# A change to a kernel

A Trainium2 kernel in raw Bass. Each change is traced through the code before it is run; then its result is given, and at the end why.

## The inputs

From the reference program:

~~~python
D_MODEL = 1024
BATCH = 1
SEQ = 256
DEPTH = 2
GRID_W = 64
CTX_LEN = 256
N_MIXERS = 2
MIXER_ATTN = 0
MIXER_POOL = 1
N_HEADS = 8
HEAD_DIM = 64
V_DIM = 2 * HEAD_DIM
QK_WIDTH = N_HEADS * 2 * HEAD_DIM
V_WIDTH = N_HEADS * V_DIM
ROPE_BASE = 10000.0
ROPE_PAIRS_PER_AXIS = HEAD_DIM // 4
POOL_WINDOWS = (2, 4, 8, 16)
N_POOL_GROUPS = len(POOL_WINDOWS)
POOL_GROUP = D_MODEL // N_POOL_GROUPS
D_FF = -(-8 * D_MODEL // (3 * 256)) * 256
Q_BLOCK = 128
ALPHA = (2.0 * DEPTH) ** 0.25
BETA = (8.0 * DEPTH) ** -0.25
LN_EPS = 1e-5
N_MOD = 6
N_ATTN_LAYERS = (DEPTH + 1) // 2
N_POOL_LAYERS = DEPTH // 2
DEPTH_2 = 1
NORM_EPS = 1e-6
REL_BUCKETS = 32
REL_MAX_DIST = 2048
A_HEADS = 8
A_IDX_HEADS = 4
A_IDX_DIM = 64
A_TOPK_MAX = 256
B_HEADS = 8
B_KV_HEADS = 2
B_GROUP = B_HEADS // B_KV_HEADS
B_CMP_LEN = 32
B_CMP_STRIDE = 16
B_SEL_LEN = 64
B_SEL_TOPK_MAX = 16
B_WINDOW = 512
B_Q_BLOCK = 64
C_GROUPS = ((128, 1), (512, 4), (2048, 16))
C_HEADS_PER_GROUP = 4
C_PAD = 2048
def setup_inputs(seed=0):
    out = dict(first_inputs(seed))
    for name, value in second_inputs(seed + 1).items():
        if name != "x":
            out[name + "_2"] = value
    return out
def setup_inputs(seed=0):
    import zlib
    import numpy as np
    out = dict(_drawn_inputs(seed))
    spreads = {}
    factors = {'b_mod': 4.26,
     'attn_lambda': 8.0,
     'attn_subln_g': 22.889,
     'pool_scale': 20.444,
     'qk_norm_g_2': 3.462}
    for name, (base, spread) in spreads.items():
        noise = np.random.default_rng([zlib.crc32(name.encode()), seed]).standard_normal(out[name].shape)
        drawn = base * np.exp(spread * noise) if base else spread * noise
        out[name] = jnp.asarray(drawn.astype(out[name].dtype))
    for name, factor in factors.items():
        out[name] = (out[name] * factor).astype(out[name].dtype)
    return out
~~~

## The kernel

This version passes the check below. Parts that the changes do not touch are left out, as marked.

~~~python
from contextlib import ExitStack
import numpy as np
import concourse.bass as bass
from concourse import mybir
F32 = mybir.dt.float32
F32R = mybir.dt.float32r
ALU = mybir.AluOpType
ACT = mybir.ActivationFunctionType
AX = mybir.AxisListType.X
P = 128
SEQ = 256
TT = SEQ // P
D = 1024
KC = D // P
NB = 512
# ... lines 16 to 69 left out
def shape_constants():
    t = np.arange(SEQ)
    inv = np.power(np.float32(10000.0), -np.arange(16, dtype=np.float32) / np.float32(16))
    row = np.repeat(np.arange(SEQ // GRID_W, dtype=np.float32), GRID_W)
    col = np.tile(np.arange(GRID_W, dtype=np.float32), SEQ // GRID_W)
    ang = np.concatenate([row[:, None] * inv, col[:, None] * inv], axis=-1).astype(np.float32)
# ... lines 76 to 82 stand in the diff
    cmp_mask = np.where(cend[None, :] <= t[:, None], 0.0, NEG).reshape(TT, P, N_CMP)
    cmp_mask = cmp_mask.transpose(1, 0, 2).reshape(P, -1)
    table = np.concatenate([np.eye(P), rope_cos, causal, cmp_mask], axis=1).astype(np.float32)
    d = SEQ - 1 - np.arange(SROW)
    n = np.maximum(d, 0)
    exact = BUCKETS // 2
    nf = np.maximum(n, 1).astype(np.float32)
    large = exact + (np.log(nf / np.float32(exact)) / np.float32(np.log(MAX_DIST / exact))
                     * np.float32(BUCKETS - exact)).astype(np.int32)
    bucket = np.where(n < exact, n, np.minimum(large, BUCKETS - 1))
    onehot = ((bucket[None, :] == np.arange(BUCKETS)[:, None]) & (d >= 0)).astype(np.float32)
    rowmask = np.zeros((REL_HEADS, SROW), np.float32)
# ... lines 95 to 97 left out
    pool = np.zeros((len(POOL_WINDOWS), SEQ, SEQ), np.float32)
    for g, w in enumerate(POOL_WINDOWS):
        lo, hi = np.clip(t - w // 2, 0, SEQ), np.clip(t + w - w // 2, 0, SEQ)
        inside = (t[:, None] >= lo[None, :]) & (t[:, None] < hi[None, :])
        pool[g] = inside / (hi - lo)[None, :].astype(np.float32) - np.eye(SEQ)
# ... lines 103 to 109 stand in the diff
    out = []
    def add(key, w, kg, chunks, lo, hi, at=None):
        at = kg * PK if at is None else at
        src = w[at * P:(at + chunks) * P, lo:hi].rearrange("(c p) n -> p c n", p=P)
# ... lines 114 to 143 left out
    for kind, nb, br, kg in DENSE:
        key = dense_key(kind, nb, br) + (kg,)
# ... lines 146 to 157 left out
def build(nc, a, out, scratch):
    panels = w_panels(a)
    panel_at = {key: i for i, (key, *_) in enumerate(panels)}
    with ExitStack() as ctx:
        def sb(name, cols, parts=P):
            return ctx.enter_context(nc.sbuf_tensor(name, [parts, cols], F32))
        def sem(name):
            return ctx.enter_context(nc.semaphore(name))
        def v3(ap, a_):
            return ap.rearrange("p (a b) -> p a b", a=a_)
# ... lines 168 to 180 left out
        big = sb("big", 16384)
# ... lines 182 to 186 left out
        y_tok = sb("y_tok", TT * D)[:].rearrange("p (t n) -> p t n", t=TT)
# ... lines 188 to 210 left out
        srow, mod_rows = srow_raw[0:REL_HEADS, :], srow_raw[:, 0:D // 4]
        posT = sb("posT", 32)
        lam = sb("lam", 8)
# ... lines 214 to 220 stand in the diff
        ffT = [v3(p_[:], FC) for p_ in ff_parts]
        whole = v3(big[:, 6144:10240], KC)
        lat_whole = v3(big[:, 6144:6144 + KC * SEQ], KC)
        shift_sums = v3(big[:, 11264:13312], KC)
        pool_m = v3(big[:, 13312:15360], TT * 4)
        pscale = big[:, 15360:16384]
        pooledT = v3(big[:, 2048:4096], KC)
# ... lines 228 to 231 left out
        prob = [aux[:, 9216 + NB * i:9216 + NB * i + NB] for i in range(6)] + \
               [big[:, 10240 + NB * i:10240 + NB * i + NB] for i in range(2)]
        aT = v3(y_tok[:, 1, :], 2)
        o_rows = [y_tok[:, 0, 0:NB], y_tok[:, 0, NB:2 * NB], big[:, 11264:11264 + NB], aT[:, 0, :]]
        z = v3(big[:, 0:TT * ZW], TT)
        ft = v3(big[:, TT * ZW:TT * ZW + 28 * SEQ], 28)
# ... lines 238 to 240 left out
        y_flat = y_tok.rearrange("p t n -> p (t n)")
# ... lines 242 to 263 left out
        colsrc, possrc, oh_sb, rm_sb, rel_sb = (
            big[0:N_COLS, 0:P], big[0:32, 128:256], big[0:32, 256:640], big[0:REL_HEADS, 640:1024],
            big[0:32, 1024:1024 + REL_HEADS])
        lam_in = v3(big[:, 1100:1356], 4)
        lnsrc = big[0:8 * KC, 1356:1356 + P]
        banks_raw = ctx.enter_context(nc.psum_tensor("bank", [P, 8 * NB], F32))
        psum = [banks_raw[:, NB * i:NB * i + NB] for i in range(8)]
        filled = [sem(f"bank_filled{i}") for i in range(8)]
        emptied = [sem(f"bank_emptied{i}") for i in range(8)]
        w_landed = [sem(f"w_landed{i}") for i in range(RING)]
        w_used = sem("w_used")
        w_hi, w_lo, w_lo_mix, h_hi = sem("w_hi_by_act"), sem("w_lo_by_dve"), sem("mix_lo_by_pool"), sem("h_hi_done")
        odd_whole = sem("odd_chunks_whole")
        w_hi_first = sem("w_hi_first_by_dve")
        mod_landed = [sem(f"mod_landed{i}") for i in range(MODS)]
        mod_acc = sem("mod_acc")
        tokens_landed = [sem(f"tokens_landed{q}") for q in range(QUARTERS)]
        w_first_landed = [sem(f"w_first_half_landed{i}") for i in range(RING)]
# ... lines 282 to 287 stand in the diff
        rows_landed, poolm_landed, psc_landed = sem("rows_landed"), sem("pool_m_landed"), sem("pscale_landed")
        srow_done, srow_stored, bias_landed = sem("srow_done"), sem("srow_stored"), sem("bias_landed")
        consts_done, csil_done = sem("consts_done"), sem("csil_done")
        dve_step = sem("dve_step")
        rope_done, x_done, g1_used, g2_used, ln_used = (
            sem("rope_done"), sem("x_done"), sem("g1_used"), sem("g2_used"), sem("ln_rows_used"))
        var_done, rstd_done = sem("var_done"), sem("rstd_done")
        nmax_done, probs_done, o_done = sem("nmax_done"), sem("probs_done"), sem("o_done")
        sq_done, x_gained, mix_done = sem("sq_done"), sem("x_gained"), sem("mix_done")
        x_pooled = sem("x_pool_input")
        ssq_done, y_centred, xn_first = sem("x_squares_done"), sem("y_centred_by_act"), sem("xn_first_tile")
        mean_done = sem("first_tile_mean")
        gate_scaled, pool_w_gated = sem("pool_gate_row"), sem("pool_w_gated")
        xn_done, dup_done, k_normed = sem("xn_done"), sem("dup_done"), sem("k_normed")
        z_sq_used = sem("z_squares_used")
        xc_done, ckd_done = sem("xc_done"), sem("ckd_done")
        rel_used, l_done, exp2_done, p_done = (
            sem("rel_used"), sem("logits_done"), sem("exp2_done"), sem("p_done"))
        cmp_l_done, cmp_exp_done, cmp_p_done, spread_done, v_spread_done = (
            sem("cmp_logits_done"), sem("cmp_exp_done"), sem("cmp_p_done"), sem("spread_done"), sem("v_spread_done"))
        low_copied = sem("low_halves_copied_by_act")
        out_stored = sem("out_stored")
# ... lines 310 to 318 left out
        rest_loads = [
            (lnsrc[0:4 * KC, :], a["ln_g"].rearrange("l k (n p) -> (l k n) p", p=P)),
            (lnsrc[4 * KC:8 * KC, :], a["ln_b"].rearrange("l k (n p) -> (l k n) p", p=P)),
            (possrc, a["nsa_cmp_pos_2"][0].rearrange("v (l j) d -> (v l) (j d)", j=2)),
            (oh_sb, a["const_onehot"]),
            (rm_sb, a["const_rowmask"]),
# ... lines 325 to 330 stand in the diff
                 "dense": (0, 1, 2, 3), "pairs": (2, 3, 5, 6, 0, 1), "pre": (4, 5, 6, 7), "score": (4, 5, 6, 7), "out": (4, 5),
                 "tables": (3,)}
        turn = {name: 0 for name in POOLS}
        def turned(stage, ch):
# ... lines 335 to 337 left out
        def result(eng, key):
            b, n = where[key]
            eng.wait_ge(filled[b], n)
            return psum[b]
        def empties(ins, key):
            ins.then_inc(emptied[where[key][0]], 1)
        def wait_emptied(eng, key):
            b, n = where[key]
            eng.wait_ge(emptied[b], n)
# ... lines 347 to 534 left out
        def _(pe):
            released = [0]
            next_panel = [0]
            def take(key, pool="gemm"):
                b = POOLS[pool][turn[pool] % len(POOLS[pool])]
                turn[pool] += 1
                if uses[b]:
                    pe.wait_ge(emptied[b], uses[b])
                uses[b] += 1
                where[key] = (b, uses[b])
                return psum[b]
            def fills(ins, key):
                ins.then_inc(filled[where[key][0]], 1)
# ... lines 548 to 560 left out
            def mm(o, l, r, start, stop, **kw):
                return nc.tensor.matmul(o, l, r, start=start, stop=stop, **kw)
# ... lines 563 to 695 left out
            def mod_columns_first(n, pool):
# ... lines 697 to 700 left out
                fills(ins, ("modcol", n))
            def mod_sums(comp):
                pe.wait_ge(mod_acc, 2 * turn_of[comp] + 2)
                if mod_is_row(comp):
                    for half in range(2):
                        bank = take(("mod", comp, half), "misc")
                        fills(mm(bank[:, :], ones[:, :], modacc[:, half, :], True, True), ("mod", comp, half))
                elif comp in IN_TWO_STEPS:
                    bank = take(("mod", comp, 0), "misc")
                    for q in range(4):
                        ins = mm(bank[32 * q:32 * q + 32, 0:D // 4], ones[:, 0:32],
                                 modacc_raw[:, q * (D // 4):(q + 1) * (D // 4)], True, True)
                    fills(ins, ("mod", comp, 0))
                else:
                    bank = take(("mod", comp, 0), "misc")
                    for j in range(KC):
                        ins = mm(bank[:, j:j + 1], modacc_raw[:, j * P:(j + 1) * P], ones[:, 0:1], True, True)
                    fills(ins, ("mod", comp, 0))
            def mod_columns(comp):
                wait_emptied(pe, ("mod", comp, 0))
                bank = take(("mod", comp, 1), "misc")
                for s in range(2):
                    ins = mm(bank[:, 4 * s:4 * s + 4], mod_rows[:, s * P:(s + 1) * P], quarter4[:, :], True, True)
                fills(ins, ("mod", comp, 1))
            def x_transposes_by_tile(stage, version, pools, idle):
                keep_busy(*idle)
                for tt in range(TT):
                    for ch in range(KC):
                        if ch % PK == 0:
                            pe.wait_ge(xn_done if tt else xn_first, 2 * version + 1 + ch // PK)
                        key = turned(stage, ch)
                        if tt == 0 and ch % 2 == 0:
                            take(key, pools[ch // PK])
                        part = turned_part(psum[where[key][0]], ch)
                        ins = nc.tensor.transpose(part[:, tt * P:(tt + 1) * P], y_tok[:, tt, ch * P:(ch + 1) * P], ident)
                        if tt == TT - 1 and ch % 2:
                            fills(ins, key)
# ... lines 738 to 744 left out
            def ffn_block_in_pairs(name, nb):
                sides = [(half * 256 + s * P, (name, side, s, nb)) for half, side in enumerate("gu") for s in range(2)]
                def chunks(w, key, lo, kg, cs_):
                    bank = psum[where[key][0]]
                    for c in cs_:
                        mm(bank[:, :], w[0][:, c, lo:lo + P], h_pair[:, kg * PK + c, :],
                           kg == 0 and c == 0, False, skip_group_check=True)
                        ins = mm(bank[:, SEQ:], w[1][:, c, lo:lo + P], hT[0][:, kg * PK + c, :],
                                 False, kg == 1 and c == PK - 1, skip_group_check=True)
                    return ins
                for kg in range(2):
                    w = panel((name + "_in", nb, kg), True, kg == 1)
                    if kg == 0:
                        for part, cs_ in by_half((name + "_in", nb, kg), 0, PK):
                            for lo, key in sides:
                                if part == 0:
                                    take(key, PAIR_POOL[name])
# ... lines 762 to 764 left out
                    else:
                        for lo, key in sides:
                            ins = chunks(w, key, lo, kg, range(PK))
                            fills(ins, key)
# ... lines 769 to 771 left out
            def ffn(name):
                for nb in range(FNB):
# ... lines 774 to 778 left out
                    banks = [take((name, "g", nb), PAIR_POOL[name]), take((name, "u", nb), PAIR_POOL[name])]
                    for kg in range(2):
# ... lines 781 to 786 left out
                        if nb == 0:
                            for c, wx, hx, head, end in sweeps(name + "_h", (name + "_in", nb, kg),
                                                               range(kg * PK, kg * PK + PK),
                                                               lambda c: (turned(name + "_h", c),)):
                                for half in range(2):
                                    for s in range(2):
                                        lo = half * 256 + s * P
                                        ins = mm(banks[half][:, s * 256:s * 256 + 256], w[wx][:, c - kg * PK, lo:lo + P],
                                                 hT[hx][:, c, :], head and kg == 0 and s == 0, end and kg == 1,
                                                 skip_group_check=True)
                                    if end and kg == 1:
                                        fills(ins, (name, "gu"[half], nb))
                        else:
                            for half in range(2):
# ... lines 801 to 803 left out
                                if kg == 1:
                                    fills(ins, (name, "gu"[half], nb))
# ... lines 806 to 809 left out
            def tokens(ch, pool):
                pe.wait_ge(tokens_landed[ch // 2], 32)
                transposes(("pre", ch), [t_[:, tt, ch * P:(ch + 1) * P] for t_ in (y_tok, x_tok) for tt in range(TT)],
                           pool)
            def small_tables():
                pe.wait_ge(rest_landed, 16 * N_REST_LOADS)
                bank = take("tables", "tables")
                nc.tensor.transpose(bank[:, 0:8 * KC], lnsrc, ident[0:8 * KC, 0:8 * KC])
                nc.tensor.transpose(bank[:, 64:96], possrc, ident[0:32, 0:32])
                fills(mm(bank[0:REL_HEADS, 96:96 + SROW], rel_sb, oh_sb, True, True), "tables")
            pe.wait_ge(consts_done, 1)
            for _ in range(18):
                mm(psum[0][:, 0:P], ones[:, :], ones[:, :], True, True)
# ... lines 823 to 832 left out
            def keys(hg, kg, j):
# ... lines 834 to 836 left out
                if kg == 0:
                    take(("K", h), "dense")
                bank = psum[where[("K", h)][0]]
# ... lines 840 to 842 left out
                if kg == 1:
                    fills(ins, ("K", h))
                if j == 3:
                    release(key, ins, ("K", h) if kg == 1 else None)
            def queries(hg, kg, between=None):
                key = ("qkv", hg, kg)
                w = panel(key)
                for pr in range(2):
                    if kg == 0:
                        take(("Q", 2 * hg + pr), "out" if hg == 0 else "dense")
                    bank = psum[where[("Q", 2 * hg + pr)][0]]
# ... lines 854 to 859 left out
                    if kg == 1:
                        fills(ins, ("Q", 2 * hg + pr))
                    if pr == 0 and between is not None:
                        between()
                release(key, ins, ("Q", 2 * hg + 1) if kg == 1 else None)
            def vals(hg, kg, tt):
# ... lines 866 to 868 left out
                if kg == 0:
                    take(("V", hg, tt), "dense")
                bank = psum[where[("V", hg, tt)][0]]
                for c in range(PK):
                    ins = product(bank, token_tile(hcT, kg * PK + c, tt), [x[:, c, :] for x in held["v"]],
                                  kg == 0 and c == 0, kg == 1 and c == PK - 1)
                if kg == 1:
# ... lines 876 to 893 stand in the diff
                             True, True), ("S", u, m))
            def turn_probs(u):
                pe.wait_ge(probs_done, u + 1)
                transposes(("PT", u), [prob[u % 8][:, kb * P:(kb + 1) * P] for kb in range(4)], "misc")
            def values(u):
                hg, qt, j = UNITS0[u]
                h = 4 * hg + j
                if u % 4 == 0:
                    take(("O", u // 4), "out")
# ... lines 903 to 906 left out
                for kb in range(4):
                    ins = mm(o[:, j * P:(j + 1) * P], probs_turned(u)[:, kb * P:(kb + 1) * P],
                             v_tok[:, kb, h * P:(h + 1) * P], kb == 0, kb == 3)
                if u % 4 == 3:
                    fills(ins, ("O", u // 4))
            def keys_quarter(q):
                i, half = opening_panels(q)[0]
                w = [panel_part(i, 0), panel_part(i, 1)]
                for x, y in ((0, 0), (1, 0), (0, 1)):
                    if x:
                        wait_lo(pe, i, half)
                    for ch in (2 * q, 2 * q + 1):
# ... lines 919 to 923 left out
                        for h in range(4):
                            if (ch, x, y) == (0, 0, 0):
                                take(("K", h), "dense")
                            ins = mm(psum[where[("K", h)][0]], w[x][:, ch % PK, h * P:(h + 1) * P], hcT[y][:, ch, :],
                                     (ch, x, y) == (0, 0, 0), (ch, x, y) == (KC - 1, 0, 1))
                            if (ch, x, y) == (KC - 1, 0, 1):
                                fills(ins, ("K", h))
                if half == 0:
                    release_first_half(("qkv", 2, q // 2), ins)
                else:
                    release(("qkv", 2, q // 2), ins, ("K", 3) if q == QUARTERS - 1 else None)
            def queries_quarter(q, between=None):
# ... lines 936 to 939 left out
                for pr in range(2):
                    if q == 0:
                        take(("Q", pr), "out")
                    bank = psum[where[("Q", pr)][0]]
# ... lines 944 to 949 left out
                    if q == QUARTERS - 1:
                        fills(ins, ("Q", pr))
# ... lines 952 to 955 left out
                else:
                    release(("qkv", 0, q // 2), ins, ("Q", 1) if q == QUARTERS - 1 else None)
            def next_tokens(q):
                mod_columns_first(q, "misc")
                for ch in (2 * q, 2 * q + 1):
                    tokens(ch, "misc")
            def first_keys_and_queries():
                keep_busy("dense", 4)
                for q in range(QUARTERS):
                    keys_quarter(q)
                    if q < QUARTERS - 1:
                        mod_rows_first(q + 1, "misc")
                        queries_quarter(q, lambda: next_tokens(q + 1))
# ... lines 969 to 976 stand in the diff
                    if i == 1:
                        mod_sums(2)
                    if i % 2 == 1:
# ... lines 980 to 985 left out
                        mod_sums(3)
                    if i == 7:
                        mod_columns(3)
# ... lines 989 to 1004 stand in the diff
                    scores(8 * hg + u + 1)
                    for i in (u + 2, u + 3):
                        vals(hg, i // 4, i % 4)
# ... lines 1008 to 1021 left out
            def wo_by_sweeps(kg, tts):
                key = ("wo", 0, kg)
                w = held["o", 0] = panel(key, False)
                for wx, hx in ((0, 0), (1, 0)):
                    if wx:
                        wait_lo(pe, panel_at[key])
                    for c in range(PK):
                        if not wx:
                            pe.wait_ge(h_hi, HIGHS_BEFORE["oT"] + 2 * kg + c // 2 + 1)
                        for tt in tts:
                            if kg == 0 and (wx, c) == (0, 0):
                                take(("wo", 0, tt), "dense")
                            mm(psum[where[("wo", 0, tt)][0]], token_tile(hT, kg * PK + c, tt)[0], w[wx][:, c, :],
                               kg == 0 and (wx, c) == (0, 0), False)
                for tt in tts:
                    for c in range(PK):
                        if tt == 0:
                            wait_emptied(pe, ("oT", 2 * kg + c // 2))
                        ins = mm(psum[where[("wo", 0, tt)][0]], token_tile(hT, kg * PK + c, tt)[1], w[0][:, c, :],
                                 False, kg == 1 and c == PK - 1)
                    if kg == 1:
                        fills(ins, ("wo", 0, tt))
                if len(tts) == TT:
                    release(key, ins, ("wo", 0, TT - 1) if kg == 1 else None)
            def wo(nb, kg, tt):
                if tt == 0:
                    held["o", nb] = panel(("wo", nb, kg))
                if kg == 0:
                    take(("wo", nb, tt), "dense")
# ... lines 1051 to 1054 left out
                if kg == 1:
                    fills(ins, ("wo", nb, tt))
# ... lines 1057 to 1075 left out
            o_transposes(1, "misc")
# ... lines 1077 to 1080 left out
            x_transposes_by_tile("ffn0_h", 0, ("out", "misc"), ("misc", 10))
            ffn("ffn0")
            keep_busy("misc", 4)
            pe.wait_ge(poolm_landed, 16)
            for kt in range(TT):
                for ch in range(KC):
                    if ch % PK == 0:
                        pe.wait_ge(xn_done if kt else xn_first, 3 + ch // PK)
                    if kt == 0:
                        take(("pl", ch), "gemm" if ch < len(POOLS["gemm"]) else "misc")
                    bank = psum[where[("pl", ch)][0]]
                    lo, hi = POOL_REACH[kt]
                    ins = mm(bank[:, lo:hi], y_tok[:, kt, ch * P:(ch + 1) * P],
                             pool_m[:, kt * 4 + ch // 2, lo:hi], kt == 0, kt == TT - 1, skip_group_check=True)
                    if kt == TT - 1:
                        fills(ins, ("pl", ch))
            w, = panel(("pool", 0, 0))
            pe.wait_ge(pool_w_gated, 1)
            for tt in range(TT):
                for nb in range(2):
                    for ch in range(PK * nb, PK * nb + PK):
                        wait_emptied(pe, ("pl", ch))
                    bank = take(("poolw", nb, tt))
                    for g in (2 * nb, 2 * nb + 1):
                        for c in range(2):
                            ins = mm(bank[:, (g % 2) * 256:(g % 2) * 256 + 256],
                                     pooledT[:, 2 * g + c, tt * P:(tt + 1) * P], w[:, 2 * g + c, :],
                                     c == 0, c == 1)
                    fills(ins, ("poolw", nb, tt))
            release(("pool", 0, 0), ins, ("poolw", 1, TT - 1))
            x_transposes_by_tile("ffn1_h", 2, ("gemm", "misc"), ("misc", 12))
            ffn("ffn1")
            x_transposes_by_tile("z_h", 3, ("gemm", "misc"), ("misc", 10))
            dense_w = {}
            def dense_piece(piece, pool):
# ... lines 1116 to 1119 left out
                if kg == 0:
                    take(key + (tt,), pool)
# ... lines 1122 to 1134 left out
                if last:
                    fills(ins, key + (tt,))
                if tt == TT - 1:
                    release(key + (kg,), ins, key + (tt,) if last else None)
            def scores2(u, pool):
# ... lines 1140 to 1145 left out
                for half, s in order:
# ... lines 1147 to 1149 left out
                    if b not in banks:
                        banks[b] = take(("S2", u, b), pool)
                    ends[b] = mm(banks[b][:, lo:lo + nk], ft[rows, qb, qt * P:(qt + 1) * P], ft[rows, kb, 0:nk],
                                 True, True)
                for b, ins in ends.items():
                    fills(ins, ("S2", u, b))
# ... lines 1156 to 1162 left out
            def values2(u):
# ... lines 1164 to 1166 left out
                if at == 0:
                    take(key, "O2")
                bank = psum[where[key][0]]
                outs = [bank[half * HD:(half + 1) * HD, at * P:(at + 1) * P] for half in range(2)]
                if kind == "B":
# ... lines 1172 to 1174 left out
                    for half in range(2):
                        mm(outs[half], v_spread[:, pr // 2, 2 * (pr % 2) + half, :], pcT[:, qt, :], True, False)
                for i in range(prob_chunks(u)):
                    wait_emptied(pe, ("PT2", u, i))
                for s in range(segs):
                    for kb in range(nkb):
                        for half in range(2):
                            b = (half * segs + s) * nkb + kb
                            col = value_column(kind, 2 * pr + half, s)
                            ins = mm(outs[half], z[:, kb, col:col + HD],
                                     probs_turned2(u, b // 4)[:, b % 4 * P:(b % 4 + 1) * P],
                                     kind != "B" and s == 0 and kb == 0, s == segs - 1 and kb == nkb - 1)
                if at == 3:
                    fills(ins, key)
            def cmp_scores():
                wait_emptied(pe, "kcT")
                banks = [take(("cmpS", half), "cmp") for half in range(2)]
                for qt in range(TT):
                    for i in range(4):
                        for half in range(2):
                            rows = slice(half * HD, (half + 1) * HD)
                            lo = (qt * 4 + i) * 16
                            ins = mm(banks[half][:, lo:lo + N_CMP], ft[rows, 8 + i, qt * P:(qt + 1) * P],
                                     kcT[rows, i // 2, :], True, True)
                            if qt == TT - 1 and i == 3:
                                fills(ins, ("cmpS", half))
            def cmp_values():
                pe.wait_ge(spread_done, 1)
                fills(mm(take("v_rows", "cmp")[:, 0:2 * HD], spread, cmp_k[:, 2 * P:], True, True), "v_rows")
# ... lines 1204 to 1211 left out
            def index_scores(qt):
# ... lines 1213 to 1215 left out
                for j in range(2):
                    rows = slice(j * HD, (j + 1) * HD)
                    bank = take(("I", qt, j), "z")
                    for pr in range(2):
                        ins = mm(bank[:, pr * 256:pr * 256 + nk], ft[rows, 5 + pr, qt * P:(qt + 1) * P],
                                 ft[rows, 7, 0:nk], True, True)
                    fills(ins, ("I", qt, j))
# ... lines 1223 to 1225 left out
            def compress():
                w, = panel(("cmp", 0, 0))
                pe.wait_ge(xc_done, 1)
                bank = take("cmp", "z")
                for l in range(16):
                    for i in range(4):
                        ins = mm(bank[32 * i:32 * i + N_CMP, 0:HD], xc[:, i, l, :], w[:, i // 2 * 16 + l, :],
                                 l == 0, l == 15)
                fills(ins, "cmp")
# ... lines 1235 to 1258 left out
            held = tuple(where[turned("z_h", ch)][0] for ch in range(0, KC, 2))
            POOLS["z"] = tuple(b for b in range(8) if b not in held) + held
            for nb, (lo, hi) in enumerate(Z_BLOCKS[:Z_BESIDE]):
                gemm("z", lambda tt, c: token_tile(hT, c, tt), range(TT), nb, hi - lo, HALVES,
                     inputs=lambda c: (turned("z_h", c),), pool="z")
# ... lines 1264 to 1302 left out
            def mixed_transposes(half):
                pe.wait_ge(mix_done, half + 1)
                for ch in range(PK * half, PK * half + PK, 2):
                    transposes(turned("mixed", ch), [y_tok[:, tt, c * P:(c + 1) * P] for c in (ch, ch + 1)
# ... lines 1307 to 1310 left out
            gemm_by_tile("w_out", lambda tt, c: token_tile(hT, c, tt), HALVES, lambda c: (turned("mixed", c),), pool="mixA",
# ... lines 1312 to 1316 left out
        def _(act):
# ... lines 1318 to 1323 left out
            def highs(stage, dst, func, kw=lambda ch: {}, chunks=range(KC)):
                for lo in range(chunks[0], chunks[-1] + 1, PK):
                    for ch in range(lo, lo + PK):
                        part = turned_part(result(act, turned(stage, ch)), ch)
                        nc.scalar.activation(dst[:, ch, :], part, func, **kw(ch)).then_inc(h_hi, 1)
                    if func == ACT.Identity:
                        for ch in range(lo + 1, lo + PK, 2):
                            part = turned_part(psum[where[turned(stage, ch)][0]], ch)
# ... lines 1332 to 1334 left out
            def row_load(dst, src, sem_):
                act.dma_start(dst, src.partition_broadcast(P)).then_inc(sem_, 16)
            def bias_row(dst, l, comp, sem_):
                row_load(dst, a["b_mod"][l, comp * D:(comp + 1) * D], sem_)
# ... lines 1339 to 1345 left out
            for dst, src in small_loads:
                act.dma_start(dst, src).then_inc(cols_landed, 16)
            act.wait_ge(c_landed, 32)
            nc.scalar.activation(cs[:, 0:16].rearrange("p (j c) -> p c j", c=2), cs_in, ACT.Silu).then_inc(csil_done, 1)
# ... lines 1350 to 1356 stand in the diff
                centred[0] += 1
                act.wait_ge(mean_done, centred[0])
                y = y_tok[:, 0, :]
                nc.scalar.activation(y, y, ACT.Identity, bias=neg_mean).then_inc(y_centred, 1)
                act.wait_ge(rstd_done, ROOTS_BEFORE_TILES + 2 * n + 1)
                act.wait_ge(y_centred, centred[0])
                for half in range(2):
                    y = y_tok[:, 0, half * NB:half * NB + NB]
# ... lines 1365 to 1392 left out
                    act.wait_ge(lam_sum, 1)
                    nc.scalar.activation(lam[:, 2:4], lam[:, 0:2], ACT.Exp).then_inc(lam_exp, 1)
            def key_copy(h):
                empties(nc.scalar.activation(kT[:, h, :], result(act, ("K", h))[:, :], ACT.Copy), ("K", h))
# ... lines 1397 to 1402 stand in the diff
            def exps(u):
                act.wait_ge(nmax_done, u + 1)
                if u >= 8:
# ... lines 1406 to 1411 left out
                for m, dst in enumerate((prob[u % 8], tmp[:, u % 2, :])):
                    o = NMIN + 2 * (u % 4) + m
                    s = (SUM0, SUM1)[m] + u
                    empties(nc.scalar.activation(dst, result(act, ("S", u, m))[:, :], ACT.Exp,
# ... lines 1416 to 1427 left out
            def scores_out(hg):
# ... lines 1429 to 1439 left out
                    o_highs(0)
                value_copy(hg, 2)
                value_copy(hg, 3)
# ... lines 1443 to 1454 stand in the diff
            scores_out(0)
            for u in range(4):
                probs_copy(u)
            split_to(8)
            key_copy(4)
            squares(0)
# ... lines 1461 to 1474 stand in the diff
                probs_copy(u)
            split_to(14)
            probs_copy(12)
# ... lines 1478 to 1487 left out
            row_load(big[:, 11264:13312], a["const_pool_sums"], rows_landed)
# ... lines 1489 to 1546 left out
            for tt in range(TT):
                split_to(last_panel("z", 1) + tt)
                act.wait_ge(x_done, tt + 1)
                nc.scalar.activation(y_tok[:, tt, :], x_tok[:, tt, :], ACT.Square,
# ... lines 1551 to 1615 left out
            def pair_out(u):
                key, at = out_group(u)
                if at == 3:
                    src = result(act, key)[:, :]
                    dst = out_high(u // 4)
                    src = src.rearrange("p (t n q) -> p t n q", t=TT, n=2) if UNITS2[u][0] == "C" else v3(src, 4)
                    nc.scalar.activation(dst, src, ACT.Copy, scale=0.5).then_inc(pair_hi, 1)
# ... lines 1623 to 1685 left out
        def _(dve):
            steps = [0]
            V = nc.vector
            def step(ins):
                ins.then_inc(dve_step, 1)
                steps[0] += 1
# ... lines 1692 to 1701 left out
            def lows(stage, dst, shift=None, scale=None, chunks=range(KC)):
                assert highs[0] == HIGHS_BEFORE[stage] + chunks[0]
                for ch in chunks:
                    key = turned(stage, ch)
# ... lines 1706 to 1714 left out
                    hi = dst[0][:, ch, :].bitcast(F32)
                    if shift is not None:
                        ins = V.tensor_tensor(dst[1][:, ch, :], full, hi, ALU.subtract)
                    elif scale is not None:
                        ins = V.scalar_tensor_tensor(dst[1][:, ch, :], part, scale(ch), hi, ALU.mult, ALU.subtract)
                    else:
                        ins = V.tensor_tensor(dst[1][:, ch, :], part, hi, ALU.subtract)
# ... lines 1722 to 1820 left out
            def mod_finish(comp):
                if mod_is_row(comp):
                    for half in range(2):
                        cols_ = slice(half * NB, half * NB + NB)
                        bank = result(dve, ("mod", comp, half))
                        dst = (g1row if comp % 6 == 2 else g2row)[:, cols_]
                        dve.wait_ge(g_landed[comp % 6], 16 * (comp // 6 + 1))
                        empties(V.tensor_tensor(dst, bank[:, :], dst, ALU.add), ("mod", comp, half))
# ... lines 1829 to 1864 left out
            def turn_pair(kind, pr):
                buf = (kT[:, 2 * pr:2 * pr + 2, SEQ:] if kind == "K" else qT[:, 2 * pr:2 * pr + 2, :])
                t = v3(tmp[:, 0, :], 2)
                if pr == 0 and kind == "K":
                    dve.wait_ge(turn_landed, 32)
# ... lines 1870 to 1878 stand in the diff
                dve.wait_ge(rope_done, ropes[0])
            ropes = [0]
            def maxima(u):
                result(dve, ("S", u, 0))
# ... lines 1883 to 1936 left out
                        o_lows(0)
                split_to(first + 3)
                combine(8 * hg + 7)
# ... lines 1940 to 1947 stand in the diff
            mod_finish(2)
            mod_product(2)
            mod_product(3)
# ... lines 1951 to 1959 left out
            turn_pair("K", 2)
            turn_pair("K", 3)
# ... lines 1962 to 1965 left out
            turn_pair("Q", 2)
            turn_pair("Q", 3)
# ... lines 1968 to 1978 left out
            def residual_piece(stage, gate, nb, tt):
                sl = slice(nb * NB, nb * NB + NB)
                y = y_tok[:, tt, sl]
# ... lines 1982 to 2026 left out
            def normalise_second():
                for half in range(2):
                    y = y_tok[:, 1, half * NB:half * NB + NB]
# ... lines 2030 to 2036 left out
            def affine(dst, tt, gain_row, bias_row):
                step(V.scalar_tensor_tensor(dst, y_tok[:, tt, :], mean(tt), gain_row, ALU.subtract, ALU.mult))
                settle()
                return V.scalar_tensor_tensor(dst, dst, rstd(tt), bias_row, ALU.mult, ALU.add)
            def x_from_normalised(ln, signal=None, between=None, tiles=range(TT)):
# ... lines 2042 to 2044 left out
                for tt in tiles:
                    step(V.tensor_tensor(x_tok[:, tt, :], y_tok[:, tt, :], ln_rows[:, 0, :], ALU.mult))
# ... lines 2047 to 2067 left out
            def whole_halves(name, side, nb):
                lows_read[0] += 1
                dve.wait_ge(low_copied, lows_read[0])
                dst = v3(gate_sum if side == "g" else up_sum, 2)
                empties(V.tensor_tensor(dst, both_banks(name, side, nb)[:, :, 0:SEQ], dst, ALU.add), (name, side, 0, nb))
# ... lines 2073 to 2530 left out
        def _(pool):
# ... lines 2532 to 2541 left out
            def inverse_root(src, dst, exponent):
                roots[0] += 1
                pool.wait_ge(var_done, roots[0])
                nc.gpsimd.tensor_tensor(dst, src, exponent, ALU.pow).then_inc(rstd_done, 1)
# ... lines 2546 to 2603 left out
        def _(sp):
            def row_load(dst, src, sem_):
                sp.dma_start(dst, src.partition_broadcast(P)).then_inc(sem_, 16)
# ... lines 2607 to 2656 left out
~~~

## The check

Each version is built for the chip and then run in the instruction-level simulator with its race detector on. The run must end, and the outputs must be finite and agree with the reference within bounds. A version can fail by a data race, a semaphore race, a deadlock, NaN or inf, wrong values, a read of memory that it has not written, or a refusal by the build. The simulator fills memory that was never written with NaN and refuses most reads of bytes that still belong to an earlier tile.

## Change 1, to the kernel above

~~~diff
--- before.py
+++ after.py
@@ -76,7 +76,6 @@
     cos, sin = np.cos(ang), np.sin(ang)
     rope_cos = np.concatenate([cos, cos, cos, cos], 1).T
     rope_sin = np.concatenate([-sin, sin, -sin, sin], 1).T
-    swap = np.eye(P)[np.arange(P) ^ 32]
     dist = P + np.arange(P)[:, None] - np.arange(SEQ)[None, :]
     causal = np.where(dist >= 0, 0.0, NEG)
     cend = np.arange(N_CMP) * CMP_STRIDE + CMP_LEN - 1
@@ -103,7 +102,7 @@
     sums = pool.astype(np.float64).sum(1).astype(np.float32)
     sums = np.repeat(sums, KC // len(POOL_WINDOWS), axis=0).reshape(-1)
     pool = pool.reshape(len(POOL_WINDOWS), TT, P, SEQ).transpose(2, 1, 0, 3)
-    turned = np.ascontiguousarray(np.concatenate([swap, rope_sin], axis=1).astype(np.float32))
+    turned = np.ascontiguousarray(rope_sin.astype(np.float32))
     return {"const_table": table, "const_turn": turned, "const_onehot": onehot, "const_rowmask": rowmask,
             "const_pool": np.ascontiguousarray(pool.reshape(P, -1)).astype(np.float32), "const_pool_sums": sums}
 def w_panels(a):
@@ -214,7 +213,9 @@
         qT = v3(big[:, 0:2048], HEADS)
         kT = v3(big[:, 2048:6144], HEADS)
         v_tok = v3(big[:, 6144:10240], 4)
-        swap, rope_sin = big[:, 11776:11904], big[:, 11904:12160]
+        rope_sin = big[:, 11904:12160]
+        turn_bufs = [y_tok[:, 1, NB * i:NB * i + NB] for i in range(2)]
+        query_turn_bufs = [y_tok[:, 0, NB * i:NB * i + NB] for i in range(2)]
         h_pair = h_both[:].rearrange("p (c m) -> p c m", c=KC)
         hT = [h_pair[:, :, x * SEQ:x * SEQ + SEQ] for x in range(2)]
         hcT = [v3(p_[:], KC) for p_ in (hc_hi, hc_lo)]
@@ -282,6 +283,7 @@
         c_landed, rest_landed, whole_done = sem("c_landed"), sem("rest_landed"), sem("even_chunks_whole")
         table_landed, cols_landed, lam_landed = sem("table_landed"), sem("cols_landed"), sem("lam_landed")
         turn_landed = sem("rope_turn_landed")
+        swap_landed = {(kind, pr): sem(f"swapped_{kind}{pr}_landed") for kind in "KQ" for pr in range(4)}
         ln_landed, g_landed = sem("ln_landed"), {2: sem("g1_bias_landed"), 5: sem("g2_bias_landed")}
         lam_sum, lam_exp, gates_done = sem("lam_sum"), sem("lam_exp"), sem("gates_done")
         pair_hi = sem("pair_out_hi")
@@ -325,6 +327,8 @@
             (rel_sb, a["rel_bias_2"]),
         ]
         block = ctx.enter_context(nc.Block())
+        def turn_buffer(kind, pr):
+            return (query_turn_bufs if (kind, pr) in (("Q", 0), ("Q", 1)) else turn_bufs)[pr % 2]
         uses, where = [0] * 8, {}
         POOLS = {"gemm": (0, 1, 2, 3, 4, 5), "misc": (6, 7), "z": (0, 1, 2, 3), "side": (4, 5, 6, 7), "unit": (0, 1, 4, 5, 6), "mix": (2, 3), "O2": (7,),
                  "unitA": (1, 4, 0), "mixA": (5, 6, 2, 3), "cmp": (6, 7, 7), "mixed": (0, 1, 4, 7),
@@ -876,18 +880,11 @@
                     fills(ins, ("V", hg, tt))
                 if tt == 3:
                     release(key, ins, ("V", hg, tt) if kg == 1 else None)
-            def swap_keys(pr):
-                for h in (2 * pr, 2 * pr + 1):
-                    wait_emptied(pe, ("K", h))
-                pe.wait_ge(turn_landed, 32)
-                fills(mm(v3(take(("swapK", pr), "misc"), 2), swap, kT[:, 2 * pr:2 * pr + 2, SEQ:], True, True), ("swapK", pr))
-            def swap_queries(pr):
-                wait_emptied(pe, ("Q", pr))
-                fills(mm(v3(take(("swapQ", pr), "misc"), 2), swap, qT[:, 2 * pr:2 * pr + 2, :], True, True), ("swapQ", pr))
+            TURNS_NEEDED = ((2, 4), (7, 8))
             def scores(u):
                 hg, qt, j = UNITS0[u]
                 h = 4 * hg + j
-                pe.wait_ge(rope_done, 4 * hg + 3 + j // 2)
+                pe.wait_ge(rope_done, TURNS_NEEDED[hg][j // 2])
                 for m in range(2):
                     rows = slice(m * HD, (m + 1) * HD)
                     fills(mm(take(("S", u, m), "score"), qT[rows, h, qt * P:(qt + 1) * P], kT[rows, h, :],
@@ -969,8 +966,6 @@
                     else:
                         queries_quarter(q)
                 next_panel[0] = RING
-                swap_keys(0)
-                swap_keys(1)
             def second_keys_and_queries():
                 for i in range(8):
                     keys(1, i // 4, i % 4)
@@ -989,16 +984,12 @@
                 queries(1, 0)
                 values(6)
                 values(7)
-                swap_keys(2)
-                swap_keys(3)
                 queries(1, 1)
                 mod_sums(4)
             def values_and_scores(hg):
                 vals(hg, 0, 0)
                 if hg == 1:
                     mod_columns(4)
-                swap_queries(2 * hg)
-                swap_queries(2 * hg + 1)
                 vals(hg, 0, 1)
                 for u in (0, 2, 4):
                     scores(8 * hg + u)
@@ -1350,7 +1341,7 @@
             for dst, src in rest_loads:
                 act.dma_start(dst, src).then_inc(rest_landed, 16)
             act.dma_start(lam_in, a["attn_lambda"][0].partition_broadcast(P)).then_inc(lam_landed, 16)
-            act.dma_start(big[:, 11776:12160], a["const_turn"]).then_inc(turn_landed, 16)
+            act.dma_start(rope_sin, a["const_turn"]).then_inc(turn_landed, 16)
             act.dma_start(table[:, P:], a["const_table"][:, P:]).then_inc(turn_landed, 16)
             centred = [0]
             def normalise_first(n):
@@ -1397,6 +1388,16 @@
             def query_copy(pr):
                 empties(nc.scalar.activation(qT[:, 2 * pr:2 * pr + 2, :], v3(result(act, ("Q", pr))[:, :], 2), ACT.Copy,
                                              scale=-HD ** -0.5), ("Q", pr))
+            def swap_pair(kind, pr):
+                src = kT[:, 2 * pr:2 * pr + 2, SEQ:] if kind == "K" else qT[:, 2 * pr:2 * pr + 2, :]
+                dst = v3(turn_buffer(kind, pr), 2)
+                for key in ((("K", 2 * pr), ("K", 2 * pr + 1)) if kind == "K" else (("Q", pr),)):
+                    wait_emptied(act, key)
+                if pr >= 2:
+                    act.wait_ge(rope_done, (3, 4)[pr % 2] if kind == "K" else 3 + pr)
+                for b in range(4):
+                    act.dma_start(dst[32 * b:32 * b + 32], src[32 * (b ^ 1):32 * (b ^ 1) + 32])\
+                        .then_inc(swap_landed[kind, pr], 16)
             def value_copy(hg, tt):
                 empties(nc.scalar.activation(v_tok[:, tt, hg * NB:hg * NB + NB], result(act, ("V", hg, tt))[:, :],
                                              ACT.Copy), ("V", hg, tt))
@@ -1443,12 +1444,17 @@
                 exps(8 * hg + 6)
                 split_to(first + 3)
                 exps(8 * hg + 7)
-            for h in range(3):
-                key_copy(h)
+            key_copy(0)
+            key_copy(1)
+            swap_pair("K", 0)
+            key_copy(2)
             split_to(4)
+            query_copy(0)
+            swap_pair("Q", 0)
             key_copy(3)
-            query_copy(0)
             query_copy(1)
+            swap_pair("K", 1)
+            swap_pair("Q", 1)
             act.wait_ge(srow_done, 1)
             act.dma_start(scratch, srow[:, :].unsqueeze(1).broadcast_to([REL_HEADS, P, SROW])).then_inc(srow_stored, 16)
             split_to(5)
@@ -1461,14 +1467,18 @@
             probs_copy(4)
             probs_copy(5)
             key_copy(5)
+            swap_pair("K", 2)
             key_copy(6)
             probs_copy(6)
             probs_copy(7)
             key_copy(7)
+            swap_pair("K", 3)
             split_to(10)
             squares(1)
             query_copy(2)
+            swap_pair("Q", 2)
             query_copy(3)
+            swap_pair("Q", 3)
             split_to(11)
             scores_out(1)
             for u in range(8, 12):
@@ -1870,9 +1880,9 @@
                 sin2 = rope_sin.unsqueeze(1).broadcast_to([P, 2, SEQ])
                 cos2 = rope_cos.unsqueeze(1).broadcast_to([P, 2, SEQ])
                 settle()
-                empties(V.tensor_tensor(t, v3(result(dve, ("swap" + kind, pr))[:, :], 2), sin2, ALU.mult), ("swap" + kind, pr))
+                dve.wait_ge(swap_landed[kind, pr], 64)
+                step(V.tensor_tensor(t, v3(turn_buffer(kind, pr), 2), sin2, ALU.mult))
                 step(V.tensor_tensor(buf, buf, cos2, ALU.mult))
-                wait_emptied(dve, ("swap" + kind, pr))
                 settle()
                 V.tensor_tensor(buf, buf, t, ALU.add).then_inc(rope_done, 1)
                 ropes[0] += 1
@@ -1940,8 +1950,8 @@
             mod_product(0)
             split_to(4)
             turn_pair("K", 0)
+            turn_pair("Q", 0)
             turn_pair("K", 1)
-            turn_pair("Q", 0)
             turn_pair("Q", 1)
             split_to(5)
             maxima_and_mixes(0, 1)
~~~

### Trace

1. The hunks, in order.
- Constants: `swap` goes. `const_turn` shrinks to `rope_sin`, [128, 256].
- Buffers: `big[:, 11776:11904]` is dropped. `turn_bufs` are the two 512-column halves of `y_tok[:, 1, :]`, and `query_turn_bufs` the halves of `y_tok[:, 0, :]`.
- Semaphores: eight `swap_landed`, one per (kind, pr).
- `turn_buffer`: Q0 and Q1 use tile 0, all others tile 1, indexed by pr % 2.
- PE: `swap_keys`, `swap_queries` and their eight "misc" takes go. `scores` waits by `TURNS_NEEDED`.
- ACT: the rope load has a new destination. `swap_pair` issues four DMAs. The key and query copies are reordered.
- DVE: `turn_pair` reads the SBUF buffer after `swap_landed` reaches 64. The order becomes K0, Q0, K1, Q1.

2. Is the permutation the same? The old matrix sent row p ^ 32 to row p. The DMAs, for b = 0, 1, 2, 3, copy source blocks 1, 0, 3, 2 into blocks 0 to 3. These are the same rows. Source and destination slices are both [32, 2, 256], step whole partitions only in dim 0, and keep the last dim contiguous. Source and destination are both SBUF and no cast is involved, so issue from ACT is legal.

3. Is the sine table placed properly? `rope_cos` and `rope_sin` have four 32-row blocks by 256 columns. `rope_sin = big[:, 11904:12160]` is 256 columns, equal to `const_turn`. `turn_landed` still gets two increments of 16, and DVE still waits for 32 before its first turn. The PE wait removed with `swap_keys` protected only the swap matrix, which nothing reads now.

4. Is the DMA count sound? Each semaphore belongs to one pair and gets 4 x 16 = 64. `dve.wait_ge(swap_landed[kind, pr], 64)` is the complete total, so partial completions cannot satisfy it. The Trainium skill's DMA page warns of two transfers sharing a semaphore under an intermediate wait; no such wait is made here.

5. Does the DMA read finished keys? `swap_pair` calls `wait_emptied(act, key)` for both heads of a K pair, or for the one Q bank. Those increments ride on the ACT copies, so program order alone is not relied upon. First trip, K0: copies 0 and 1, then the wait, then the DMAs. Middle, K1: heads 2 and 3 are copied before the call. Last, Q3: `query_copy(3)` precedes it. DVE rewrites `buf` only after the 64, so the DMA source is no longer being read.

6. Which count does each turn reach? K0 = 1, Q0 = 2, K1 = 3, Q1 = 4, K2 = 5, K3 = 6, Q2 = 7, Q3 = 8.
- `scores` for heads 0 and 1 needs 2; for heads 2 and 3 it needs 4.
- In the second group the values are 7 and 8. All four cover both the key turn and the query turn.
- Removed PE waits on K and Q emptied are covered too, because a turn follows its swap, which follows both copies.

7. Are the turn buffers reused in time with respect to earlier turns? K2 waits `rope_done` 3, while half 0 was last read by K0 (1). K3 waits 4, with K1 at 3. Q2 waits 5, after K2. Q3 waits 6, after K3. Every swap-to-swap reuse is closed by `act.wait_ge(rope_done, ...)`.

8. Are the token rows of `y_tok` still needed at the first swap? `tokens` transposes them on PE before the final K quarter. Matmuls complete in order, and K0 is filled only at that quarter, so the emptied wait covers the transposes.

9. Could the tile 0 query buffers meet `o_rows[0]` and `o_rows[1]`? Those hold outputs of O groups 0 and 1. O group 0 includes heads 2 and 3, whose scores waited for `rope_done` 4, past both Q0 and Q1 reads. No overlap arises.

10. Can the new waits form a cycle? ACT waits for `rope_done` 3 before K2; DVE finishes K0, Q0, K1 and Q1 before the first maxima. DVE turns K2, then K3; the K3 swap follows `probs_copy(7)` and `key_copy(7)` on ACT and asks only for 4. Q2 then waits for 5 and Q3 for 6, both before DVE needs the Q2 swap. The lines around DVE's later turns are left out, but no printed pair closes a cycle. Misc takes vanish two at a time, keeping the bank parity 6, 7.

11. Who else holds tile 1 of `y_tok` while K2 is swapped? The printed line is `aT = v3(y_tok[:, 1, :], 2)`. Thus `aT[:, 0, :]` is exactly `turn_bufs[0]` and `aT[:, 1, :]` exactly `turn_bufs[1]`. `o_rows[3]` is `aT[:, 0, :]`, used for the last O group, after Q3's turn, and is harmless. The other uses of `aT` are left out, and so is the body of `probs_turned`. Its shape fits: each call gives [128, 512] of transposed probabilities, and `aT` is a ring of two such rows.

12. What would follow if that ring holds the transposed probabilities? ACT's order is `probs_copy(4)`, `probs_copy(5)`, `key_copy(5)`, `swap_pair("K", 2)`, `key_copy(6)`, `probs_copy(6)`. The swap waits for K emptied and `rope_done` 3 only, and neither depends on `values(4)`. So the DMA writes `y_tok[:, 1, 0:512]` while PE may still read unit 4's row. `probs_copy(6)` then writes the same half with nothing awaiting `swap_landed`. K3 meets `values(7)` likewise: PE issues `values(6)` and `values(7)` after `queries(1, 0)`, and the swap follows `key_copy(7)` at once. None of the printed waits orders these accesses.

13. Does anything printed argue otherwise? No line shows `probs_turned` located elsewhere, and none proves that it is in `aT`. The uncertainty stays open.

14. Weighing: permutation, counts, turn order and first-group buffers close. The remaining risk is the second-group swap into `y_tok[:, 1, :]`, guarded against earlier turns but not against users of `aT`. If `aT` is live there, the detector should meet an unordered DMA write at K2 before any value is compared. The forecast is a data race, with a substantial chance of passing if `aT` is idle in that period.

Verdict before the run: it fails with a data race (chance of passing: 42 in 100).

### Result

The version failed with a data race.

~~~text
RaceCondition: Single-core race (core 0)
WRITE(y_tok) without proper synchronization with prior op READ(y_tok) which is PE instruction #541, but this WRITE is only synchronized with PE instructions through #524. The current op is SDMA packets on HWDGE queue of Activation (qActDynamicHW) engines 0,1,2,3,4,5,6,7,8,9,10,11,12,13,14,15 (#35 on engine 0).
Prior Instruction I-749 :  PE Matmult wait:S[bank_emptied3]>=3 out=[dt.float32@bank_set+2560:[[4096, 128], [1, 128]]] in=[dt.float32@big_set+6144:[[16384, 128], [1, 128]], dt.float32@y_tok_set+1024:[[2048, 128], [1, 128]]] start_tensor_calc=True stop_tensor_calc=False tile_size=(128, 128) tile_position=(0, 0) 
Current Instruction I-7286 : ACT DMACopy wait:S[rope_done]>=3 out=[dt.float32@y_tok_set+1024:[[2048, 32], [256, 2], [1, 256]]] in=[dt.float32@big_set+528640:[[16384, 32], [512, 2], [1, 256]]] queue=qActDynamicHW mode=Copy oob_is_err=True cce_op=AluOpType.bypass single_packet=False ant_dge_precooked=False  update:S[swapped_K2_landed]+=16
~~~

## Trying a fix

Step 12 found it. The K2 swap writes `y_tok` from column 1024, waiting only `rope_done` 3; PE #541 reads there into bank 5, likely in `values(4)`. PE is ordered only through #524. Waiting for `("O", 1)` after `split_to(10)` orders K2 and K3 behind all first-group reads and copies.

~~~diff
--- before.py
+++ after.py
@@ -1468,11 +1468,12 @@
             probs_copy(5)
             key_copy(5)
-            swap_pair("K", 2)
             key_copy(6)
             probs_copy(6)
             probs_copy(7)
             key_copy(7)
+            split_to(10)
+            result(act, ("O", 1))
+            swap_pair("K", 2)
             swap_pair("K", 3)
-            split_to(10)
             squares(1)
             query_copy(2)
~~~

`values(7)` fills `("O", 1)`, and PE matmuls complete in order, so both rows are idle; `probs_copy(6)` and `probs_copy(7)` then precede the swaps. The old PE swaps also followed `values(7)`, so DVE should not need an earlier signal. Waiting after `split_to(10)` likely lets `queries(1, 0)` proceed. The main risk is a cycle through a left-out split, or another user of tile 1 before Q3; a pass is somewhat more likely. Chance of passing: 66 in 100.

The patched version passed the check.

The run confirms that the K2 and K3 swaps behind `("O", 1)` break no check; the patched version was not run on a chip. That the place after `split_to(10)` is needed was a guess at left-out lines, untested alone. The patch cures the fault and gives up issuing both swaps before `values(7)` and `split_to(10)`. "Waiting only `rope_done` 3" is false: `swap_pair` also has `wait_emptied(act, key)`, which orders the copies of its own keys.

## Why change 1 failed

The rule, from the message and the Trainium skill's overview of the architecture, is that engines are ordered only by semaphores. Before the change the swapped rows went into a "misc" bank, which `take` guards with `emptied`, and PE issued `swap_keys(2)` after `values(7)`; no swap wrote `y_tok`.

A chip would be harmed too: a DMA landing early would replace probabilities with keys.

The trace in hindsight. The forecast of a data race was right, and step 12 decided it. Steps 11 and 12 guessed that `probs_turned` lies in `aT`, as its body is left out; the message bears them out, since the matmul reads that row. The K3 swap against the reads of half 1, and the later write by `probs_copy(6)`, follow from the same order but were not reported by any run.

To carry over. When scratch is placed in an existing buffer, list every alias of those columns. The scratch write must be ordered after the last earlier read and write through each alias, and the next write there must be ordered after the scratch's last read. The order may come directly from a wait or through a chain of waits. A wait on the scratch's own earlier use does not by itself give this order.
